# A change to a kernel

A Trainium2 kernel in raw Bass. Each change is traced through the code before it is run; then its result is given, and at the end why.

## The inputs

From the reference program:

~~~python
D_MODEL = 1024
BATCH = 1
SEQ = 256
DEPTH = 2
N_A_LAYERS = DEPTH // 2
N_B_LAYERS = DEPTH - N_A_LAYERS
LRU_WIDTH = 1280
LRU_BLOCK = 256
LRU_HEADS = LRU_WIDTH // LRU_BLOCK
CONV_WIDTH = 4
LRU_C = 8.0
N_HEADS = 8
N_KV_HEADS = 4
HEAD_DIM = 128
KV_GROUP = N_HEADS // N_KV_HEADS
MOBA_BLOCK = 256
MOBA_TOPK = 3
Q_CHUNK = 16
REL_BUCKETS = 32
REL_MAX_DIST = 128
D_FF = -(-8 * D_MODEL // (3 * 256)) * 256
RMS_EPS = 1e-6
NEG_INF = -1e30
N_META = 16
CHUNK = 128
PAD = CHUNK - N_META
EPS = 1e-6
CONV_A_WIDTH = D_MODEL
CONV_A_K = 3
SSD_HEAD_DIM = 64
SSD_HEADS = D_MODEL // SSD_HEAD_DIM
SSD_INNER = SSD_HEADS * SSD_HEAD_DIM
SSD_GROUPS = 4
SSD_STATE = 128
SSD_CONV_K = 4
SSD_CONV_DIM = SSD_INNER + 2 * SSD_GROUPS * SSD_STATE
RET_HEADS = 4
RET_QK_DIM = 256
RET_V_DIM = D_MODEL // RET_HEADS
RET_WIDTH = RET_HEADS * RET_V_DIM
ROPE_BASE = 10000.0
SB_HEADS = 8
SB_HEAD_DIM = D_MODEL // SB_HEADS
SB_WIDTH = SB_HEADS * SB_HEAD_DIM
N_BRANCH = 4
BRANCH_WIDTH = D_MODEL
def setup_inputs(seed=0):
    out = dict(first_inputs(seed))
    for name, value in second_inputs(seed + 1).items():
        if name != "x":
            out[name + "_2"] = value
    return out
def setup_inputs(seed=0):
    import zlib
    import numpy as np
    out = dict(_drawn_inputs(seed))
    spreads = {}
    factors = {'norm_mix': 4.208,
     'norm_ffn': 3.295,
     'lru_b_gates': 8.0,
     'kv_mod_b': 3.901,
     'kv_norm': 8.0,
     'ssd_conv_b_2': 2.855,
     'ssd_norm_2': 3.995,
     'norm_ffn_post_2': 3.164}
    for name, (base, spread) in spreads.items():
        noise = np.random.default_rng([zlib.crc32(name.encode()), seed]).standard_normal(out[name].shape)
        drawn = base * np.exp(spread * noise) if base else spread * noise
        out[name] = __import__('jax').numpy.asarray(drawn.astype(out[name].dtype))
    for name, factor in factors.items():
        out[name] = (out[name] * factor).astype(out[name].dtype)
    return out
~~~

## The kernel

This version passes the check below. Parts that the changes do not touch are left out, as marked.

~~~python
from collections import namedtuple
from contextlib import ExitStack
import numpy as np
import concourse.bass as bass
from concourse import mybir
F32 = mybir.dt.float32
F32R = mybir.dt.float32r
ALU = mybir.AluOpType
ACT = mybir.ActivationFunctionType
AX = mybir.AxisListType
P = 128
D = 1024
SEQ = 256
META = 16
TOK = META + SEQ
# ... lines 16 to 21 left out
BANKS = 4
NS = 8
HI_AHEAD = 6
LO_AHEAD = 5
KB = 8
KEYS = ((0, 128), (128, 128), (256, 16))
SEG = ((0, 0, 272), (272, 128, 144), (416, 256, 16))
PACK = 432
MOD_SECTIONS = 14
MOD_TILES = MOD_SECTIONS * DT8
MOD_FIRST = 2 * DT8
# ... lines 33 to 42 left out
PCOLS = _n
# ... lines 44 to 50 left out
BIASW = 384
Chunk = namedtuple("Chunk", "g t part at kb final slot gen cut")
class Phase:
    def __init__(self, name, kind, n, rhs="H", parts=(8,), off=0, T=TOK, l=0, t0=0, norm=None, lead=1, mods=0,
                 raw=0, raw_of=None, raw_rhs=None, plain=False, quiet=0):
        self.name, self.kind, self.n, self.parts, self.rhs = name, kind, n, parts, rhs
        self.off, self.T, self.l, self.t0, self.norm, self.lead, self.mods = off, T, l, t0, norm, lead, mods
        self.raw, self.raw_of, self.raw_rhs = raw, raw_of, raw_rhs
        self.plain, self.quiet = plain, quiet
        self.lead_in = 2 if raw_of in SHIFT else 0
        pair = kind in ("glu", "cx", "merge", "merge_split", "rotate")
        self.units = n // 2 if pair else n
        self.count = {s: self.units for s in SIGNALS.get(kind, ())}
        if raw and kind in ("act", "vtok", "conv_split") and name != "lru_y":
            self.count["gated"] = raw
        if raw and kind == "glu":
            self.count["gated"] = self.count["joined"] = raw // 2
    def order(self):
        if self.kind in ("merge", "merge_split"):
            return [(t, 0) for t in (0, 2, 4, 6, 1, 3, 5, 7)] + \
                [(4 * i + j, 0) for i in range(2, self.n // 4) for j in (0, 2, 1, 3)]
        if len(self.parts) > 1:
            return [(4 * i + j, q) for i in range(self.n // 4) for q in range(len(self.parts)) for j in range(4)]
        return [(t, 0) for t in range(self.n)]
    def groups(self):
        if self.kind in ("merge", "merge_split"):
            return [[x] for x in self.seq[:4]] + [self.seq[4:6], self.seq[6:8]] + [[x] for x in self.seq[8:]]
        return [self.seq[:self.lead]] + [[x] for x in self.seq[self.lead:]]
# ... lines 79 to 83 left out
def plan():
    seq = dict(off=META, T=SEQ)
    mix = dict(raw=10, raw_of="mix0", raw_rhs="HX", plain=True, **seq)
    ph = [Phase("lru_x", "conv_split", 10, mods=10, **mix),
          Phase("lru_gates", "gates", 10, "XC", (4,), mods=8, plain=True, **seq),
          Phase("lru_y", "act", 10, mods=6, **mix),
          Phase("lru_out", "resid", 8, "XC", (5, 5), norm="ffn0", mods=10, plain=True, **seq),
          Phase("ffn_up0", "glu", 44, lead=4, mods=34, quiet=8, raw=4, raw_of="ffn0", raw_rhs="RA", **seq),
          Phase("ffn_down0", "resid", 8, "F", (8, 8, 6), norm="kv", mods=20, **seq),
          Phase("kv_k", "act", 4, lead=4, raw=4, raw_of="kv", raw_rhs="H", **seq),
          Phase("kv_v", "vtok", 4, raw=4, raw_of="kv", raw_rhs="H", **seq),
          Phase("q", "act", 8, "Y", **seq),
          Phase("attn_out", "resid", 8, norm="ffn1", lead=4, **seq),
          Phase("ffn_up1", "glu", 44, lead=4, mods=8, raw=4, raw_of="ffn1", raw_rhs="RA", **seq),
# ... lines 98 to 110 stand in the diff
               Phase(f"mix_out{l}", "act", 8, "M", l=l, norm=f"post{l}", lead=4, **tail),
               Phase(f"ffn_up{2 + l}", "glu", 44, l=l, lead=4, raw=44, raw_of=f"fpre{l}", raw_rhs="H", **tail),
               Phase(f"ffn_down{2 + l}", "act", 8, "F", (8, 8, 6), l=l, norm=f"fpost{l}", **tail)]
    count = {s: 0 for s in ("mixed", "high", "low", "turned", "copied", "gated", "joined")}
    used, first, g, cut = [0] * BANKS, 0, 0, 0
    for p in ph:
# ... lines 117 to 120 left out
        tiles = list(dict.fromkeys(t for t, _ in p.order()))
# ... lines 122 to 136 left out
    at = MOD_FIRST
# ... lines 138 to 143 left out
    return ph
class Own:
# ... lines 146 to 150 left out
    def wait(self, ins=None, back=0):
        if ins is not None:
            self.mark(ins)
# ... lines 154 to 161 stand in the diff
    return buf[:, c:c + 1]
def two_layer_pair(nc, a, out):
    ph = plan()
    by = {p.name: p for p in ph}
    ctx = ExitStack()
    with ctx:
        base = nc.sbuf_base + 31 & ~31
        top = [base]
        def place(name, shape, dt=F32, at=None):
            size = int(np.prod(shape[1:])) * 4
            if at is None:
                at = top[0]
# ... lines 174 to 177 left out
        raw = place("raw", [P, NS, KB * P])
# ... lines 179 to 187 left out
        M = place("merged", [P, DT8, TOK])
# ... lines 189 to 191 left out
        RB = place("rel_bias", [32, 8], at=m_at + 4 * BIASW)
        CI = place("conv_in", [P, BANKS, TOK + 4])
        CO = place("conv_out", [P, BANKS, TOK])
        ACS = place("acs", [16, TOK])
        RSTD = place("rstd", [P, TOK])
        PV = place("params", [P, PCOLS])
        BR = place("bias_row", [8, BIASW], at=top[0])
        CS = place("consts", [P, CCOLS])
        ONES = place("ones", [P, P])
# ... lines 201 to 204 left out
        def tiles(name, shape, tile, dt=F32):
            return place(name, shape, dt, at=region + (int(tile * TOK) * 4 + 31 & ~31))
# ... lines 207 to 214 left out
        XC, YB = tiles("xc", [P, LT, SEQ], 0), tiles("y_branch", [P, LT, SEQ], 10)
        LA = tiles("lru_a", [P, LT, SEQ], 40)
        Yh, Yl = tiles("y_hi", [P, DT8, TOK], 0, F32R), tiles("y_lo", [P, DT8, TOK], 8, F32R)
        AK, AQ = tiles("a_k", [P, 4, SEQ], 16), tiles("a_q", [P, 8, SEQ], 20)
        AV = tiles("a_v", [P, 2, 512], 28)
        AL, APT = tiles("a_logits", [P, 2, 384], 32), tiles("a_probs_t", [P, 2, 384], 35)
        U = tiles("u", [P, DT8, TOK + 2], 16)
        XS, BC, Z = tiles("s_xs", [P, 8, TOK], 16), tiles("s_bc", [P, 8 * TOK], 24), tiles("s_z", [P, 8, TOK], 32)
        XT = tiles("s_xdt", [P, 3, D], 40)
        CB = tiles("s_cb", [P, 4, PACK], 0)
        SE = tiles("s_decay", [P, 3, PACK], 6.4)
        SQ, SR = tiles("s_squares", [P, 2, TOK], 11.3), tiles("s_roots", [P, 2, TOK], 13.4)
        YBh, YBl = tiles("yb_hi", [P, DT8, TOK], 16, F32R), tiles("yb_lo", [P, DT8, TOK], 32, F32R)
# ... lines 228 to 236 stand in the diff
        B = [ctx.enter_context(nc.psum_tensor(f"side{i}", [P, 512], F32)) for i in range(4)]
        def sem(name):
            return ctx.enter_context(nc.semaphore(name))
# ... lines 240 to 242 left out
        bank_free = [sem(f"bank_free{i}") for i in range(BANKS)]
        sig = {s: sem(s) for s in ("mixed", "high", "low", "turned", "copied", "gated", "joined")}
# ... lines 245 to 254 left out
        sp_u, sp_w, sp_ln = sem("sp_u"), sem("sp_w"), sem("sp_ln")
        side = {n: sem(n) for n in (
            "x_scale", "x_in", "x_shift", "lru_tapped", "gate_tanh", "gate_in", "gate_a", "gate_m2", "gate_sqrt",
# ... lines 258 to 264 stand in the diff
        stored, tapped, tail_clear, merged = sem("stored"), sem("tapped"), sem("tail_clear"), sem("merged")
        stat_no = {n: i for i, n in enumerate(["mix0", "ffn0", "kv", "ffn1", "pre0", "post0", "fpre0", "fpost0", "pre1",
                                               "post1", "fpre1", "fpost1"])}
        raw_first, at = {}, 0
        for n in ("ffn0", "kv", "ffn1", "pre0", "fpre0", "pre1", "fpre1"):
            raw_first[n] = at + (n in SHIFT or n == "pre0")
            at = raw_first[n] + DT8
# ... lines 272 to 278 left out
        suffix = CS[:, CCOL["suffix"]:CCOL["suffix"] + P]
        incl = CS[:, CCOL["incl"]:CCOL["incl"] + PACK]
        strict = CS[:, CCOL["strict"]:CCOL["strict"] + PACK]
        cos, sin = (CS[:, CCOL[n]:CCOL[n] + TOK] for n in ("cos", "sin"))
# ... lines 283 to 361 left out
        def _(pool):
            own = Own(pool, pool_own)
            def add_up(sem_, first, src, total, off, n, done):
                for k in range(1, DT8):
                    pool.wait_ge(sem_, first + k + 1)
                    before = src[:, 0, off:off + n] if k == 1 else total[:, 0:n]
                    ins = pool.tensor_tensor(total[:, 0:n], before, src[:, k, off:off + n], ALU.add)
# ... lines 369 to 381 left out
        def _(pe):
# ... lines 383 to 394 left out
            def gates(p, x):
# ... lines 396 to 400 left out
                for g in range(2):
                    for k in range(2):
                        last = plain(bank[s][:, g * SEQ:(g + 1) * SEQ], x, 2 * g + k, rhs_of["XC"],
                                     2 * (t // 2) + k, 0, SEQ, k == 0, k == 1)
                last.then_inc(chunk_done, 1)
            def group(p, xs, ready, seen, beside=None):
# ... lines 407 to 412 left out
                for k in range(max(x.kb for x in xs)):
                    if beside is not None and k in beside:
                        beside[k]()
                    for x in xs:
                        if k >= x.kb:
                            continue
                        raw = x.t < p.raw
# ... lines 420 to 434 left out
                        last = product(bank[p.bank[x.t]][:, 0:p.T + more], x, k, rhs, x.at + k, off - more, p.T + more,
# ... lines 436 to 438 left out
            def turn(p, t):
# ... lines 440 to 447 left out
                for i, (q, n) in enumerate(keys):
                    last = pe.transpose(b[0:n, i * P:(i + 1) * P], CO[:, s, q:q + n], ident)
                last.then_inc(sig["turned"], 1)
            def sum_up(name, n):
                pe.wait_ge(squares_added, stat_no[name])
                last = pe.matmul(B[0][:, 0:n], ONES[:, :], SUM1[:, 0:n], start=True, stop=True)
                if name == "pre0":
                    last = pe.matmul(B[1][:, 0:TOK], ONES[:, :], SUM2[:, 0:TOK], start=True, stop=True)
                last.then_inc(sum_done, 1)
            def attention():
# ... lines 458 to 463 left out
                def turn_probs(h):
# ... lines 465 to 467 left out
                    for i in range(3):
                        last = pe.transpose(B[2][:, i * P:(i + 1) * P], AL[:, h % 2, i * P:(i + 1) * P], ident)
                    last.then_inc(side["att_t"], 1)
# ... lines 471 to 478 left out
                def head(i):
                    if 2 <= i <= 9:
                        turn_probs(i - 2)
                    if i < 8:
                        pe.wait_ge(bank_free[by["q"].bank[i]], by["q"].use[i] + 1)
                        scores(i)
                    if i >= 3:
                        values(i - 3)
# ... lines 487 to 497 stand in the diff
                for n, (c, q0, m) in enumerate(SEG):
                    last = pe.matmul(b[:, q0:q0 + m], v[:, n, vcols], w[:, c:c + m], start=n == 0, stop=n == 2)
                return last
            def state_space(l):
                def turn_steps():
                    pe.wait_ge(side["dt_acs"], l + 1)
                    for i in range(2):
                        for n, (q, w) in enumerate(KEYS):
                            src = SD[0:16, 6, q:q + w] if i == 0 else ACS[0:16, q:q + w]
                            last = pe.transpose(B[0][0:w, 48 * i + 16 * n:48 * i + 16 * n + 16], src, CS[0:16, 0:16])
                    last.then_inc(side["dt_turned"], 1)
                def turn_x(m):
                    if m == 0:
                        pe.wait_ge(side["dt_cols"], l + 1)
                        pe.wait_ge(sig["high"], by[f"s_x{l}"].end["high"])
                    if m >= 3:
                        pe.wait_ge(side["x_scaled"], 6 * l + m - 2)
                    n, half = m // 2, m % 2
                    q, w = KEYS[n]
                    for j in range(4):
                        last = pe.transpose(B[1 + m % 3][0:w, j * P:(j + 1) * P], XS[:, 4 * half + j, q:q + w], ident)
                    last.then_inc(side["x_turned"], 1)
# ... lines 520 to 526 stand in the diff
                        turn_steps()
                    elif i < 4:
                        turn_x(2 * i - 2)
# ... lines 530 to 538 left out
                def sum_group(g):
# ... lines 540 to 542 left out
                    pe.matmul(B[3][:, 0:TOK], ONES[:, :], SQ[:, 0, :], start=True, stop=True).then_inc(side["y_sum"], 1)
                def head(i):
                    if 1 <= i <= 16:
                        outputs(i - 1)
                    if i >= 6 and i % 4 == 2:
                        sum_group((i - 6) // 4)
# ... lines 549 to 551 left out
                run(f"up_b{l}", (side["side_lo"], 8 + 24 * l),
                    beside=lambda t: head(16 + t // 2) if t in (0, 2, 4) else None)
            def retention(l):
# ... lines 555 to 569 left out
                def sum_head(h):
# ... lines 571 to 573 left out
                    pe.matmul(B[h % 2][:, 0:TOK], ONES[:, :], RSQ[:, 2 * h, :], start=True, stop=True).then_inc(side["y_sum"], 1)
                def beside(c):
# ... lines 576 to 582 left out
                run(f"r_g{l}", beside=beside)
                run(f"up_c{l}", (side["side_lo"], 16 + 24 * l), beside=lambda t: sum_head(2 + t // 2) if t in (0, 2) else None)
            def stick_breaking(l):
                p = by[f"b_kq{l}"]
                pe.wait_ge(sig["copied"], by[f"b_v{l}"].end["copied"] + 2)
                def scores(h):
                    for t in (2 * h, 2 * h + 1):
# ... lines 590 to 608 stand in the diff
                    if h:
                        pe.wait_ge(side["side_lo"], 24 + 24 * l + h)
                    weighted(B[3], BV, slice(h * P, (h + 1) * P), SW[:, h % 2]).then_inc(side["sb_o"], 1)
                def head(i):
                    if i < 8:
                        scores(i)
                    if 1 <= i <= 8:
                        suffix_sums(i - 1)
                    if i >= 2:
                        outputs(i - 2)
                run(p.name, beside=lambda c: head(c // 2 - 1) if c >= 2 and c % 2 == 0 else None)
                run(f"up_d{l}", (side["side_lo"], 24 + 24 * l), beside=lambda t: head(7 + t // 2) if t in (0, 2, 4) else None)
            def run(name, ready=None, beside=None, inside=None):
                p = by[name]
                seen = [0, 0]
                for i, xs in enumerate(p.groups()):
                    if p.kind == "gates":
                        gates(p, xs[0])
                    else:
                        first = i == 0 and p.raw and p.kind != "vtok" and not p.plain
                        early = first and p.raw_of in scale_no
                        if early:
                            inside = {2: lambda: sum_up(p.raw_of, p.T if p.raw_of in SHIFT else SEQ)}
                        group(p, xs, ready, seen, inside if i == 0 else None)
                        if first and not early:
                            sum_up(p.raw_of, p.T)
                    for x in xs:
                        if beside is not None:
                            beside(x.t)
                        if p.kind == "vtok" and x.t:
                            turn(p, x.t - 1)
                if p.kind == "vtok":
                    turn(p, p.n - 1)
                if p.norm in x_no:
                    sum_up(p.norm, p.T)
# ... lines 644 to 648 left out
            for k in range(DT8):
                pe.wait_ge(squares, k + 1)
                last = pe.matmul(B[0][:, 0:SEQ], ONES[:, :], S8[:, k, META:], start=k == 0, stop=k == DT8 - 1)
# ... lines 652 to 684 left out
        def _(act):
# ... lines 686 to 700 left out
            def convolved(p, t, s):
                act.wait_ge(sig["mixed"], p.base["mixed"] + t + 1)
                dst = XS if p.t0 == 0 else BC
                act.activation(flat(dst, t, 0, p.T), CO[:, s, 0:p.T], ACT.Silu).then_inc(sig["high"], 1)
            def tile(p, x):
# ... lines 706 to 737 left out
                if p.kind == "vtok" and p.raw:
                    act.wait_ge(bank_free[s], free)
# ... lines 740 to 742 left out
                elif p.kind == "vtok":
                    if t == 0:
                        act.wait_ge(merged, 16 * p.l + (8 if p.name.startswith("r_v") else 16))
                    act.wait_ge(chunk_done, done)
                    act.wait_ge(sig["copied"], p.base["copied"] + t + 1)
                    act.copy(CO[:, s, 0:p.T], bank[s][:, 0:p.T]).then_inc(bank_free[s], 1)
                if p.kind == "act" and p.raw:
                    act.wait_ge(bank_free[s], free)
                    act.activation(AK[:, t, :], CO[:, s, 0:p.T], ACT.Identity, bias=col(SM, shift_col[p.name] + t))\
                        .then_inc(sig["gated"], 1)
                elif p.kind == "act":
                    act.wait_ge(chunk_done, done)
                    to = t
                    if p.name.startswith("b_kq"):
# ... lines 757 to 763 stand in the diff
                        func, scale = ACT.Identity, col(PV, PCOL[post_weight[p.norm[:-1]]] + 8 * p.l + t)
                    act.activation(flat(dst, to, off, p.T), bank[s][:, 0:p.T], func, scale=scale)\
                        .then_inc(bank_free[s], 1)
                if p.kind == "cx":
                    cut()
                    return
                if p.kind == "glu" and t < p.raw:
                    if t % 2 == 0:
                        act.wait_ge(bank_free[s], free)
                        bias = col(SM, shift_col[p.name] + t) if p.lead_in else 0.0
                        act.activation(CI[:, s, 3:3 + p.T], CO[:, s, 0:p.T], ACT.Silu, bias=bias).then_inc(sig["gated"], 1)
                        cut()
                    else:
                        cut()
                        act.wait_ge(sig["joined"], p.base["joined"] + t // 2 + 1)
                        act.copy(flat(Fh, t // 2, p.off, p.T), CO[:, s - 1, 0:p.T]).then_inc(sig["high"], 1)
# ... lines 780 to 782 left out
                if p.kind in ("glu", "merge", "merge_split") and t % 2 == 0:
                    func = {"glu": ACT.Silu}.get(p.kind, ACT.Sigmoid)
                    act.wait_ge(chunk_done, done)
                    if merge and t >= 8:
                        act.wait_ge(bank_free[p.bank[t - 7]], p.use[t - 7] + 1)
                    if p.name.startswith("up_a") and t == 0:
                        act.wait_ge(sig["low"], by[f"a_b{p.l}"].end["low"])
                    act.activation(CI[:, c, 3:3 + p.T], bank[s][:, 0:p.T], func).then_inc(bank_free[s], 1)
                if p.kind in ("glu", "merge", "merge_split") and t % 2:
                    q = t // 2
                    cut()
                    act.wait_ge(bank_free[s], free)
                    if p.kind == "glu":
                        act.copy(flat(Fh, q, p.off, p.T), CO[:, c, 0:p.T]).then_inc(sig["high"], 1)
                    if p.kind == "merge_split":
                        act.wait_ge(sig["mixed"], p.base["mixed"] + q + 1)
                        act.copy(flat(Mh, q, p.off, p.T), CO[:, c, 0:p.T]).then_inc(sig["high"], 1)
                    return
                if p.kind == "conv_gate":
# ... lines 802 to 808 stand in the diff
                    act.activation(SD[:, 0, :], bank[s][0:16, 0:TOK], ACT.Identity,
                                   bias=SM[0:16, EAL + 2 * p.l:EAL + 2 * p.l + 1]).then_inc(bank_free[s], 1)
                    cut()
                    act.activation(SM[0:16, EA + p.l:EA + p.l + 1], SM[0:16, EAL + 2 * p.l + 1:EAL + 2 * p.l + 2], ACT.Exp)
                    return
                if p.kind == "gates":
# ... lines 815 to 819 left out
                    act.activation(S8[:, t % 8, 0:SEQ], bank[s][:, SEQ:], ACT.Sigmoid, bias=PV[:, c + LT:c + LT + 1])\
                        .then_inc(bank_free[s], 1)
                    cut()
                    act.wait_ge(bank_free[s], free)
                    dst = M2[:, t, :] if t < 8 else CO[:, t - 8, 0:SEQ]
                    act.activation(dst, LA[:, t, :], ACT.Tanh, scale=SM[:, SPT + t:SPT + t + 1]).then_inc(side["gate_tanh"], 1)
# ... lines 826 to 860 left out
            def run(name, beside=None):
                p = by[name]
                if p.norm:
                    log_exp()
                if p.kind in tables:
                    table(tables[p.kind])
                elif p.name in acts and acts[p.name][1] is ACT.Silu:
                    table("silu_and_others")
                for x in p.seq:
                    tile(p, x)
                    if beside is not None:
                        beside(x.t)
# ... lines 873 to 934 left out
            def attention():
# ... lines 936 to 949 left out
                def head(i):
                    if i < 8:
                        exps(i)
                    if 2 <= i <= 9:
                        take_probs(i - 2)
                    if i >= 3:
                        act.wait_ge(side["att_o"], i - 2)
                        act.copy(Hh[:, i - 3, META:], B[3][:, 0:SEQ]).then_inc(side["side_hi"], 1)
# ... lines 958 to 960 left out
            def state_space(l):
                def head(i):
                    if i < 16:
                        if i >= 3:
                            act.wait_ge(side["head_y"], 16 * l + i - 2)
                        if i == 0:
                            act.wait_ge(side["dt_cols"], l + 1)
                            act.wait_ge(side["acs_low"], 16 * (l + 1))
                        if i == 8:
                            act.wait_ge(side["acs_high"], 16 * (l + 1))
                        rows = S8[:, i, :] if i < 8 else AB[:, i - 8, :]
                        for n, (c, q0, w) in enumerate(SEG):
                            ins = act.activation(SE[:, i % 3, c:c + w], rows[:, q0:q0 + w], ACT.Relu, scale=-1.0,
                                                 bias=col(SM, ATC + 16 * n + i))
                        own.wait(ins)
                        act.activation(SE[:, i % 3, :], SE[:, i % 3, :], ACT.Exp, scale=-1.0).then_inc(side["decay_exp"], 1)
                    if i >= 5 and i % 4 == 1:
                        g = (i - 5) // 4
                        act.wait_ge(side["y_gated"], 4 * l + g + 1)
                        if g:
                            act.wait_ge(side["y_sum"], 8 * l + g)
                        act.activation(SQ[:, :, :], S8[:, 2 * g:2 * g + 2, :], ACT.Square).then_inc(side["y_squared"], 1)
                    if i >= 7 and i % 4 == 3:
                        g = (i - 7) // 4
                        if g >= 2:
                            act.wait_ge(side["y32"], 16 * l + 2 * (g - 1))
                        inverse_root(B[3][:, 0:TOK], SR[:, g % 2, :], 1.0 / 256, side["y_sum"], 8 * l + g + 1, side["y_rstd"])
                    if i >= 8 and i % 4 == 0:
                        halves(16 * l, YBh, (i - 8) // 2)
# ... lines 990 to 1010 left out
            def stick_breaking(l):
# ... lines 1012 to 1022 left out
                def head(i):
                    if i < 8:
                        soft(i)
                    if 1 <= i <= 8:
                        act.wait_ge(side["sb_logw"], 8 * l + i)
                        act.activation(SW[:, (i - 1) % 2, :], SW[:, (i - 1) % 2, :], ACT.Exp).then_inc(side["sb_we"], 1)
                    if i >= 2:
                        act.wait_ge(side["sb_o"], 8 * l + i - 1)
                        act.copy(Yh[:, i - 2, :], B[3][:, 0:TOK]).then_inc(side["side_hi"], 1)
# ... lines 1032 to 1102 left out
        def _(dve):
            own = Own(dve, vec_own)
            tt, ts, stt = dve.tensor_tensor, dve.tensor_scalar, dve.scalar_tensor_tensor
            def low(dst, src, high):
                return tt(dst, src, high.bitcast(F32), ALU.subtract)
# ... lines 1108 to 1125 left out
            def tile(p, x, mods):
# ... lines 1127 to 1147 left out
                if p.kind == "conv_silu":
                    at = t + p.t0
                    w0 = PCOL["ssd_conv_w"] + 64 * p.l
# ... lines 1151 to 1166 left out
                if p.kind == "resid":
# ... lines 1168 to 1171 left out
                    stt(xr, bank[s][:, 0:SEQ], col(MOD, resid_gate[p.name] + t), xr, ALU.mult, ALU.add)\
                        .then_inc(bank_free[s], 1)
                q = t // 2
                c4 = q % BANKS if p.kind in ("merge", "merge_split") else p.bank[t - t % 2]
                if p.kind in ("glu", "merge", "merge_split") and t % 2 and t >= p.raw:
                    dve.wait_ge(chunk_done, done)
                    dve.wait_ge(bank_free[p.bank[t - 1]], p.use[t - 1] + 1)
                    f = CI[:, c4, 3:3 + T]
                    if p.name in ("up_a0", "up_a1"):
                        dst = flat(M, q, p.off, T)
                    else:
                        dst = CO[:, c4, 0:T]
                    tt(dst, f, bank[s][:, 0:T], ALU.mult).then_inc(bank_free[s], 1)
                    if p.kind in ("merge", "merge_split") and not p.name.startswith("up_a"):
                        dve.wait_ge(bank_free[s], p.use[t] + 1)
                        m = flat(M, q, p.off, T)
                        if p.kind == "merge":
                            tt(m, m, dst, ALU.add).then_inc(merged, 1)
                        else:
# ... lines 1191 to 1219 stand in the diff
                        tt(XC[:, u, :], XC[:, u, :], S8[:, u % 8, 0:SEQ], ALU.mult).then_inc(side["gate_in"], 1)
                if p.norm and t == p.n - 1:
                    if p.kind == "resid":
# ... lines 1223 to 1230 left out
                if p.kind in ("glu", "merge_split") and t % 2:
                    dve.wait_ge(sig["high"], p.base["high"] + q + 1)
                    h, l_ = (Fh, Fl) if p.kind == "glu" else (Mh, Ml)
                    low(flat(l_, q, p.off, T), CO[:, c4, 0:T], flat(h, q, p.off, T)).then_inc(sig["low"], 1)
# ... lines 1235 to 1268 left out
            def out_of_root(p, x):
# ... lines 1270 to 1277 left out
                dst = YB[:, t, :] if p.name == "lru_y" else CO[:, s, 0:T]
                if p.kind == "vtok" or p.kind == "cx" and t % 2 == 0:
                    dst = CI[:, s, 3:3 + T]
                tt(dst, ps, root, ALU.mult).then_inc(bank_free[s], 1)
                if p.kind in ("glu", "cx") and t % 2:
# ... lines 1283 to 1288 left out
                    if p.lead_in:
                        stt(CO[:, s - 1, 0:T], dst, SM[:, c:c + 1], f, ALU.add, ALU.mult).then_inc(sig["joined"], 1)
                    else:
                        tt(CO[:, s - 1, 0:T], dst, f, ALU.mult).then_inc(sig["joined"], 1)
            def take_values(p, t):
# ... lines 1294 to 1300 left out
                if V is RV and t % 2:
                    h = t // 2
                    v, m = RV[:, :, 256 * h:256 * h + 256], SM[:, VM + 3 * h:VM + 3 * h + 3]
                    dve.wait_ge(sig["copied"], p.base["copied"] + t + 3)
# ... lines 1305 to 1313 stand in the diff
            def h_tile(name, k, off, n, hi=Hh, lo=Hl):
                if k < DT8:
                    rstd = RSTD[:, off:off + n] if name == "pre0" else RSTD[:, 0:n]
                    stt(S8[:, k, off:off + n], X[:, k, off:off + n], scale_col(name, k), rstd, ALU.mult, ALU.mult)\
# ... lines 1318 to 1320 left out
            def low_h(name, k, off, n, hi, lo):
                dve.wait_ge(h_hi, 8 * split_no[name] + k + 1)
                if name in SHIFT:
                    c = SHIFT[name] + k
                    stt(lo[:, k, off:off + n], S8[:, k, off:off + n], MOD[:, c:c + 1], hi[:, k, off:off + n].bitcast(F32),
                        ALU.add, ALU.subtract).then_inc(h_lo, 1)
                else:
                    low(lo[:, k, 0:off + n], S8[:, k, 0:off + n], hi[:, k, 0:off + n]).then_inc(h_lo, 1)
            def mod_scale(name, g):
                c = SHIFT[name] + 8
                own.wait(stt(SM[:, GS:GS + 8], MOD[:, c:c + 8], 1.0, PV[:, g:g + 8], ALU.add, ALU.mult))
# ... lines 1332 to 1358 left out
            def recurrence_beside(name):
# ... lines 1360 to 1368 left out
                def beside(c):
# ... lines 1370 to 1382 left out
            def attention():
# ... lines 1384 to 1402 left out
                def head(i):
                    if i < 8:
                        logits(i)
                    if 1 <= i <= 8:
                        probs(i - 1)
                    if i >= 3:
                        h = i - 3
                        dve.wait_ge(side["side_hi"], h + 1)
                        low(Hl[:, h, META:], B[3][:, 0:SEQ], Hh[:, h, META:]).then_inc(side["side_lo"], 1)
# ... lines 1412 to 1414 left out
            def step_sizes(l):
                softplus(SD[:, 0, :], SD[:, 1, :], SD[:, 2, :], SD[:, 3, :], SD[:, 4, :], SD[:, 5, :], SD[:, 6, :], 2 + l)
                own.wait(ts(SD[:, 5, :], SD[:, 6, :], SM[0:16, EA + l:EA + l + 1], -1.0, ALU.mult, ALU.mult))
                dve.tensor_tensor_scan(ACS[:, :], ONES[0:16, 0:1].to_broadcast([16, TOK]), SD[:, 5, :], 0.0,
                                       ALU.mult, ALU.add).then_inc(side["dt_acs"], 1)
            def state_space(l):
                def take_steps():
                    dve.wait_ge(side["dt_turned"], l + 1)
# ... lines 1423 to 1425 left out
                    dve.tensor_copy(SM[0:16, ATC + 32:ATC + 48], B[0][0:16, 80:96]).then_inc(side["dt_cols"], 1)
                    dve.wait_ge(side["dt_cols"], l + 1)
                def scale_x(m):
                    n, half = m // 2, m % 2
                    w = KEYS[n][1]
                    dve.wait_ge(side["x_turned"], 6 * l + m + 1)
                    step_size = SM[0:w, DTT + 16 * n + 8 * half:DTT + 16 * n + 8 * half + 8]
# ... lines 1433 to 1444 stand in the diff
                    elif i == 4:
                        for g in range(4):
                            mask_scores(g)
                        dve.wait_ge(side["cb_masked"], 4 * l + 4)
# ... lines 1449 to 1463 left out
                def add_group(g):
                    dve.wait_ge(side["y_squared"], 4 * l + g + 1)
                    tt(SQ[:, 0, :], SQ[:, 0, :], SQ[:, 1, :], ALU.add).then_inc(side["y_sq"], 1)
# ... lines 1467 to 1472 left out
                def head(i):
                    if i < 16:
                        mix(i)
                    if i >= 3 and i % 2 and i <= 17:
                        take((i - 3) // 2)
                    if i >= 5 and i % 4 == 1 and i <= 17:
                        gate((i - 5) // 4)
                        add_group((i - 5) // 4)
                    if i >= 7 and i % 4 == 3:
                        scale((i - 7) // 4)
                    if i >= 8 and i % 4 == 0:
                        for t in ((i - 8) // 2, (i - 8) // 2 + 1):
# ... lines 1485 to 1492 stand in the diff
                dve.wait_ge(side["side_hi"], before + t + 1)
                low(lo[:, t, :], S8[:, t, :], hi[:, t, :]).then_inc(side["side_lo"], 1)
            def retention(l):
                p = by[f"r_g{l}"]
                def mask(h):
# ... lines 1498 to 1500 left out
                    c = CCOL["decay"] + h * PACK
                    tt(RP[:, h % 2, :], B[h % 2][:, 0:PACK], CS[:, c:c + PACK], ALU.mult).then_inc(side["ret_p"], 1)
                def gate(h):
                    dve.wait_ge(side["ret_copy"], 8 * l + 2 * h + 2)
                    tt(RSQ[:, 2 * h, :], RSQ[:, 2 * h, :], RSQ[:, 2 * h + 1, :], ALU.add).then_inc(side["y_sq"], 1)
                    for t in (2 * h, 2 * h + 1):
                        dve.wait_ge(bank_free[p.bank[t]], p.use[t] + 1)
                    y = S8[:, 2 * h:2 * h + 2, :]
                    own.mark(tt(y, y, RG[:, 2 * h:2 * h + 2, :], ALU.mult))
                def beside(c):
                    if c in (0, 2, 4, 5):
                        mask((0, 2, 4, 5).index(c))
                    if c in (4, 5, 6):
                        gate((4, 5, 6).index(c))
                run(p.name, beside=beside)
                gate(3)
                own.wait()
                for h in range(4):
                    dve.wait_ge(side["y_rstd"], 8 * l + 4 + h + 1)
                    for t in (2 * h, 2 * h + 1):
                        tt(S8[:, t, :], S8[:, t, :], RRT[:, h, :], ALU.mult).then_inc(side["y32"], 1)
                        if t:
                            low_side(16 + 24 * l, t - 1, Yh, Yl)
                low_side(16 + 24 * l, 7, Yh, Yl)
            def stick_breaking(l):
                def head(i):
                    n8 = 8 * l + i
                    if i < 8:
                        b = i % 2
                        dve.wait_ge(side["sb_soft"], n8 + 1)
                        if i >= 2:
                            dve.wait_ge(side["sb_r"], n8 - 1)
                        own.wait(stt(SS[:, b, :], ZS[:, b, :], 0.0, SA[:, b, :], ALU.max, ALU.add))
                        tt(SS[:, b, :], SS[:, b, :], strict, ALU.mult).then_inc(side["sb_sp"], 1)
                    if 1 <= i <= 8:
                        b = (i - 1) % 2
                        dve.wait_ge(side["sb_r"], n8)
                        if i >= 3:
                            dve.wait_ge(side["sb_o"], n8 - 2)
                        own.wait(tt(SW[:, b, :], ZS[:, b, :], B[2][:, 0:PACK], ALU.subtract))
                        ts(SW[:, b, :], SW[:, b, :], 0.0, None, ALU.min).then_inc(side["sb_logw"], 1)
                        dve.wait_ge(side["sb_we"], n8)
                        tt(SW[:, b, :], SW[:, b, :], strict, ALU.mult).then_inc(side["sb_w"], 1)
                    if i >= 2:
                        h = i - 2
                        dve.wait_ge(side["side_hi"], 24 + 24 * l + h + 1)
                        low(Yl[:, h, :], B[3][:, 0:TOK], Yh[:, h, :]).then_inc(side["side_lo"], 1)
# ... lines 1548 to 1610 left out
            def beside_cx(l):
                def first(t):
                    if l == 0 and t == 3:
                        tt(S8[:, :, 0:META], META8[:, :, :], RSTD[:, 0:META].unsqueeze(1).to_broadcast([P, DT8, META]), ALU.mult)
                    if 4 <= t <= 12:
                        h_tile(f"pre{l}", t - 4, 0 if l else META, TOK if l else SEQ)
                    if l == 0 and t >= 12:
                        if t == 12:
                            dve.wait_ge(root1_ready, 1)
                        for k in (2 * t - 24, 2 * t - 23):
                            c = PCOL["final_norm"] + k
                            own.mark(stt(X[:, k, META:], X[:, k, META:], PV[:, c:c + 1], R1[:, :], ALU.mult, ALU.mult))
                return first
# ... lines 1624 to 1630 stand in the diff
                    dve.wait_ge(bank_free[s], by[f"a_cx{l}"].bank_end[s])
                run(f"a_b{l}")
                run(f"up_a{l}")
                run(f"dt{l}")
                step_sizes(l)
                run(f"s_x{l}")
                run(f"s_bc{l}")
# ... lines 1638 to 1642 left out
                dve.wait_ge(tail_clear, 3 * l + 2)
                run(f"r_v{l}")
                retention(l)
# ... lines 1646 to 1652 stand in the diff
                run(f"mix_out{l}")
                new_x(f"post{l}", f"fpre{l}", off, n)
                run(f"ffn_up{2 + l}")
                run(f"ffn_down{2 + l}")
                new_x(f"fpost{l}", None if l else "pre1", off, n)
def chunks(w, kb=8):
    k, m = w.shape
# ... lines 1660 to 1663 left out
def constants():
# ... lines 1665 to 1668 left out
    for (c, q0, w), (k0, kn) in zip(SEG, KEYS):
        key, query = k0 + np.arange(kn)[:, None], q0 + np.arange(w)[None, :]
        cs[:kn, CCOL["incl"] + c:CCOL["incl"] + c + w] = key <= query
        cs[:kn, CCOL["strict"] + c:CCOL["strict"] + c + w] = key < query
        for h in range(4):
            at = CCOL["decay"] + h * PACK + c
# ... lines 1675 to 1688 left out
def layout(i):
# ... lines 1690 to 1720 left out
    for l in range(2):
        w, at = f["w_in_2"][l], [0]
# ... lines 1723 to 1752 left out
~~~

## The check

Each version is built for the chip and then run in the instruction-level simulator with its race detector on. The run must end, and the outputs must be finite and agree with the reference within bounds. A version can fail by a data race, a semaphore race, a deadlock, NaN or inf, wrong values, a read of memory that it has not written, or a refusal by the build. The simulator fills memory that was never written with NaN and refuses most reads of bytes that still belong to an earlier tile.

## Change 1, to the kernel above

~~~diff
--- before.py
+++ after.py
@@ -98,13 +98,13 @@
           Phase("ffn_down1", "resid", 8, "F", (8, 8, 6), norm="pre0", **seq)]
     for l in range(2):
         tail = seq if l else {}
-        ph += [Phase(f"a_cx{l}", "cx", 16, l=l, lead=4, raw=16, raw_of=f"pre{l}", raw_rhs="RB"), Phase(f"a_b{l}", "conv_gate", 8, l=l),
+        ph += [Phase(f"a_cx{l}", "cx", 16, l=l, lead=4, raw=16, raw_of=f"pre{l}", raw_rhs="RB"), Phase(f"a_b{l}", "conv_gate", 8, l=l, **tail),
                Phase(f"up_a{l}", "merge", 16, "HY", l=l, **tail),
                Phase(f"dt{l}", "dt", 1, l=l), Phase(f"s_x{l}", "conv_silu", 8, l=l),
-               Phase(f"s_bc{l}", "conv_silu", 8, l=l, t0=8), Phase(f"s_z{l}", "act", 8, l=l),
-               Phase(f"r_q{l}", "rotate", 8, l=l), Phase(f"r_k{l}", "rotate", 8, l=l),
+               Phase(f"s_bc{l}", "conv_silu", 8, l=l, t0=8), Phase(f"s_z{l}", "act", 8, l=l, **tail),
+               Phase(f"r_q{l}", "rotate", 8, l=l, **tail), Phase(f"r_k{l}", "rotate", 8, l=l),
                Phase(f"up_b{l}", "merge", 16, "HB", l=l, **tail),
-               Phase(f"r_v{l}", "vtok", 8, l=l), Phase(f"r_g{l}", "act", 8, l=l),
+               Phase(f"r_v{l}", "vtok", 8, l=l), Phase(f"r_g{l}", "act", 8, l=l, **tail),
                Phase(f"up_c{l}", "merge", 16, "HY", l=l, **tail),
                Phase(f"b_v{l}", "vtok", 8, l=l), Phase(f"b_kq{l}", "act", 16, l=l),
                Phase(f"up_d{l}", "merge_split", 16, "HY", l=l, **tail),
@@ -154,8 +154,7 @@
         self.eng.wait_ge(self.sem, self.n - back)
 def flat(buf, t, off, n):
     if len(buf.shape) == 2:
-        pitch = 384 if buf.shape[1] == 8 * 384 else TOK
-        at = t * pitch + off
+        at = t * TOK + off
         return buf[:, at:at + n]
     return buf[:, t, off:off + n]
 def col(buf, c):
@@ -228,9 +227,9 @@
         AB = tiles("acs_rows", [P, 8, TOK], 24)
         SD = tiles("s_dt", [16, 7, TOK], 6.4)
         RSQ, RRT = tiles("r_squares", [P, 8, TOK], 43.2), tiles("r_roots", [P, 4, TOK], 39.2)
-        RQ, RK = tiles("r_q", [P, 8 * TOK], 51.3), tiles("r_k", [P, 8 * TOK + P - 16], 59.3)
+        RQ, RK = tiles("r_q", [P, 8 * TOK], 51.3), tiles("r_k", [P, 8 * TOK], 59.3)
         RV, RG, RP = tiles("r_v", [P, 3, D], 16), tiles("r_g", [P, 8, TOK], 28), tiles("r_p", [P, 2, PACK], 36)
-        BK, BV, BQ = tiles("b_k", [P, 8 * 384], 16), tiles("b_v", [P, 3, D], 28), tiles("b_q", [P, 8 * TOK], 40)
+        BK, BV, BQ = tiles("b_k", [P, 8 * TOK], 16), tiles("b_v", [P, 3, D], 28), tiles("b_q", [P, 8 * TOK], 40)
         ZS, SA, SS, SW = (tiles(n, [P, 2, PACK], 48 + 4 * i) for i, n in enumerate(("b_z", "b_a", "b_s", "b_w")))
         Mh, Ml = tiles("m_hi", [P, DT8, TOK], 16, F32R), tiles("m_lo", [P, DT8, TOK], 24, F32R)
         bank = [ctx.enter_context(nc.psum_tensor(f"stream{i}", [P, 512], F32)) for i in range(BANKS)]
@@ -258,7 +257,7 @@
             "lru_gelu", "lru_y32",
             "bias_sum", "bias_row", "bias_out", "att_s", "att_max", "att_exp", "att_p", "att_t", "att_pt",
             "att_o", "side_hi", "side_lo",
-            "dt_acs", "acs_out", "acs_low", "acs_high", "dt_turned", "dt_cols", "x_turned", "x_scaled", "cb_done", "cb_masked",
+            "dt_acs", "acs_out", "acs_low", "acs_high", "dt_turned", "dt_cols", "x_turned", "x_scaled", "cb_done", "cb_masked", "rows_clear",
             "decay_exp", "decay_mix", "head_y", "y_taken", "y_gated", "y_squared", "y_sq", "y_sum", "y_rstd", "y32",
             "v_centered", "ret_s", "ret_p", "ret_y", "ret_copy", "sb_s", "sb_z", "sb_soft", "sb_sp", "sb_r",
             "sb_logw", "sb_w", "sb_we", "sb_o")}
@@ -487,11 +486,12 @@
                 run("q", split("mix1"), beside=lambda c: head(c - 1) if c else None)
                 run("attn_out", (side["side_lo"], 0),
                     inside={2: lambda: head(7), 3: lambda: head(8), 4: lambda: head(9), 5: lambda: head(10)})
-            def packed_scores(b, key, kt, q, qt, tiles=1, pitch=TOK):
+            def packed_scores(b, key, kt, q, qt, tiles=1):
                 for n, (c, q0, w) in enumerate(SEG):
+                    m = KEYS[n][1]
                     for i in range(tiles):
-                        at = pitch * (kt + i) + n * P
-                        last = pe.matmul(b[:, c:c + w], key[:, at:at + P], q[:, TOK * (qt + i) + q0:TOK * (qt + i) + q0 + w],
+                        at = TOK * (kt + i) + n * P
+                        last = pe.matmul(b[0:m, c:c + w], key[:, at:at + m], q[:, TOK * (qt + i) + q0:TOK * (qt + i) + q0 + w],
                                          start=i == 0, stop=i == tiles - 1)
                 return last
             def weighted(b, v, vcols, w):
@@ -520,7 +520,7 @@
                 def group_scores(g):
                     if g == 0:
                         pe.wait_ge(sig["high"], by[f"s_bc{l}"].end["high"])
-                    pe.wait_ge(side["x_scaled"], 6 * l + (4, 4, 5, 6)[g])
+                    pe.wait_ge(side["rows_clear"], 4 * l + g + 1)
                     packed_scores(B[g], BC, g, BC, 4 + g).then_inc(side["cb_done"], 1)
                 def front(i):
                     if i == 0:
@@ -590,19 +590,17 @@
                         pe.wait_ge(bank_free[p.bank[t]], p.use[t] + 1)
                     if h >= 2:
                         pe.wait_ge(side["sb_z"], 8 * l + h - 1)
-                    packed_scores(B[h % 2], BK, h, BQ, h, pitch=384).then_inc(side["sb_s"], 1)
+                    packed_scores(B[h % 2], BK, h, BQ, h).then_inc(side["sb_s"], 1)
                 def suffix_sums(h):
                     pe.wait_ge(side["sb_sp"], 8 * l + h + 1)
                     if h:
                         pe.wait_ge(side["sb_logw"], 8 * l + h)
                     S = SS[:, h % 2]
                     b = B[2]
-                    pe.matmul(b[:, 0:272], suffix, S[:, 0:272], start=True, stop=False)
+                    pe.matmul(b[:, 0:PACK], suffix, S[:, 0:PACK], start=True, stop=False)
                     pe.matmul(b[:, P:272], ONES[:, :], S[:, 272:416], start=False, stop=False)
-                    pe.matmul(b[:, 256:272], ONES[:, :], S[:, 416:432], start=False, stop=True)
-                    pe.matmul(b[:, 272:416], suffix, S[:, 272:416], start=True, stop=False)
-                    pe.matmul(b[:, 400:416], ONES[:, :], S[:, 416:432], start=False, stop=True)
-                    pe.matmul(b[:, 416:432], suffix, S[:, 416:432], start=True, stop=True)\
+                    both = b[:, P:416].rearrange("p (a n) -> p a n", a=2)[:, :, P:]
+                    pe.matmul(both, ONES[:, :], S[:, 416:432].unsqueeze(1).to_broadcast([P, 2, 16]), start=False, stop=True)\
                         .then_inc(side["sb_r"], 1)
                 def outputs(h):
                     pe.wait_ge(side["sb_w"], 8 * l + h + 1)
@@ -757,7 +755,7 @@
                         dst, func, scale, to = (BQ if t % 2 else BK), ACT.Copy, (P ** -0.5 if t % 2 else 1.0), t // 2
                     else:
                         dst, func, scale = acts[p.name]
-                    off = p.off if dst is M else 0
+                    off = p.off if dst is M or dst is Z or dst is RG else 0
                     if p.norm:
                         act.activation(flat(S8, t, off, p.T), bank[s][:, 0:p.T], ACT.Square).then_inc(squares, 1)
                     if p.norm:
@@ -802,7 +800,7 @@
                     act.wait_ge(chunk_done, done)
                     cut()
                     act.wait_ge(bank_free[s], free)
-                    act.copy(flat(Yh, t, 0, p.T), CI[:, s, 3:3 + p.T]).then_inc(sig["high"], 1)
+                    act.copy(flat(Yh, t, p.off, p.T), CI[:, s, 3:3 + p.T]).then_inc(sig["high"], 1)
                     return
                 if p.kind == "dt":
                     act.wait_ge(chunk_done, done)
@@ -1191,29 +1189,30 @@
                             tt(dst, m, dst, ALU.add).then_inc(sig["mixed"], 1)
                 if p.kind == "conv_gate":
                     w0 = PCOL["conv_a"] + 24 * p.l
-                    own.wait(ts(CO[:, s, 0:T], flat(U, t, 0, T), col(PV, w0 + t), None, ALU.mult))
+                    own.wait(ts(CO[:, s, 0:T], flat(U, t, p.off, T), col(PV, w0 + t), None, ALU.mult))
                     for j in (1, 2):
-                        own.wait(stt(CO[:, s, 0:T], flat(U, t, j, T), col(PV, w0 + 8 * j + t), CO[:, s, 0:T],
+                        own.wait(stt(CO[:, s, 0:T], flat(U, t, p.off + j, T), col(PV, w0 + 8 * j + t), CO[:, s, 0:T],
                                      ALU.mult, ALU.add))
                     dve.wait_ge(chunk_done, done)
                     tt(CI[:, s, 3:3 + T], CO[:, s, 0:T], bank[s][:, 0:T], ALU.mult).then_inc(bank_free[s], 1)
                     cut()
                     dve.wait_ge(sig["high"], p.base["high"] + t + 1)
-                    low(flat(Yl, t, 0, T), CI[:, s, 3:3 + T], flat(Yh, t, 0, T)).then_inc(sig["low"], 1)
+                    low(flat(Yl, t, p.off, T), CI[:, s, 3:3 + T], flat(Yh, t, p.off, T)).then_inc(sig["low"], 1)
                     return
                 if p.kind == "rotate" and t % 2:
                     e = s - 1
                     dve.wait_ge(chunk_done, done)
                     p1, p2 = bank[e][:, 0:T], bank[s][:, 0:T]
                     t1, t2, t3, t4 = CO[:, e, 0:T], CO[:, s, 0:T], CI[:, e, 3:3 + T], CI[:, s, 3:3 + T]
-                    tt(t1, p1, cos, ALU.mult)
-                    tt(t3, p1, sin, ALU.mult).then_inc(bank_free[e], 1)
-                    tt(t2, p2, sin, ALU.mult)
-                    tt(t4, p2, cos, ALU.mult).then_inc(bank_free[s], 1)
+                    c, d = cos[:, p.off:p.off + T], sin[:, p.off:p.off + T]
+                    tt(t1, p1, c, ALU.mult)
+                    tt(t3, p1, d, ALU.mult).then_inc(bank_free[e], 1)
+                    tt(t2, p2, d, ALU.mult)
+                    tt(t4, p2, c, ALU.mult).then_inc(bank_free[s], 1)
                     dve.wait_ge(bank_free[s], p.use[t] + 1)
                     dst = RQ if p.name.startswith("r_q") else RK
-                    tt(flat(dst, 2 * q, 0, T), t1, t2, ALU.subtract)
-                    tt(flat(dst, 2 * q + 1, 0, T), t3, t4, ALU.add).then_inc(sig["mixed"], 1)
+                    tt(flat(dst, 2 * q, p.off, T), t1, t2, ALU.subtract)
+                    tt(flat(dst, 2 * q + 1, p.off, T), t3, t4, ALU.add).then_inc(sig["mixed"], 1)
                 if p.kind == "gates" and t % 2:
                     dve.wait_ge(bank_free[s], p.use[t] + 1)
                     for u in (t - 1, t):
@@ -1305,9 +1304,11 @@
                     own.wait(dve.tensor_reduce(m, v, AX.X, ALU.add))
                     stt(v, m.unsqueeze(2).to_broadcast([P, 3, 256]), -1.0 / 256, v, ALU.mult, ALU.add)\
                         .then_inc(side["v_centered"], 1)
-            def run(name, beside=None):
+            def run(name, beside=None, ahead=None):
                 p = by[name]
                 for x, mods in zip(p.seq, p.mod_tiles):
+                    if ahead is not None:
+                        ahead(x.t)
                     tile(p, x, mods)
                     if beside is not None:
                         beside(x.t)
@@ -1433,12 +1434,18 @@
                     tt(XT[0:w, n, 512 * half:512 * half + 512].rearrange("p (h d) -> p h d", d=64),
                        B[1 + m % 3][0:w, :].rearrange("p (h d) -> p h d", d=64),
                        step_size.unsqueeze(2).to_broadcast([w, 8, 64]), ALU.mult).then_inc(side["x_scaled"], 1)
+                    if m >= 3:
+                        dve.wait_ge(side["x_scaled"], 6 * l + m + 1)
+                        clear(m - 2)
+                def clear(b):
+                    dve.memset(B[b][:, SEG[2][0]:PACK], 0.0).then_inc(side["rows_clear"], 1)
                 def mask_scores(g):
                     dve.wait_ge(side["cb_done"], 4 * l + g + 1)
                     tt(CB[:, g, :], B[g][:, 0:PACK], incl, ALU.mult).then_inc(side["cb_masked"], 1)
                 def front(i):
                     if i == 0:
                         take_steps()
+                        clear(0)
                     elif i < 4:
                         scale_x(2 * i - 2)
                         scale_x(2 * i - 1)
@@ -1485,8 +1492,8 @@
                             low_side(8 + 24 * l, t, YBh, YBl)
                 run(f"s_z{l}", beside=lambda c: front(c - 3) if c >= 3 else None)
                 taken(f"s_z{l}")
-                run(f"r_q{l}", beside=lambda c: head(c))
-                run(f"r_k{l}", beside=lambda c: head(8 + c))
+                run(f"r_q{l}", ahead=lambda c: head(c))
+                run(f"r_k{l}", ahead=lambda c: head(8 + c))
                 for i in range(16, 21):
                     head(i)
             def low_side(before, t, hi, lo):
@@ -1624,7 +1631,6 @@
             for l in range(2):
                 off, n = (META, SEQ) if l else (0, TOK)
                 dve.memset(U[:, :, 0:2], 0.0)
-                dve.memset(RK[:, 8 * TOK:], 0.0)
                 run(f"a_cx{l}", beside=beside_cx(l))
                 own.wait()
                 for s in range(BANKS):
@@ -1646,7 +1652,6 @@
                 run(f"up_c{l}")
                 dve.memset(BV[:, 2, :], 0.0).then_inc(tail_clear, 1)
                 dve.wait_ge(tail_clear, 3 * l + 3)
-                dve.memset(BK[:, :].rearrange("p (a n) -> p a n", a=8)[:, :, TOK:], 0.0)
                 run(f"b_v{l}")
                 stick_breaking(l)
                 run(f"up_d{l}")
~~~

### Trace

1. The hunks in order:
 - The plan gives `**tail` to a_b, s_z, r_q and r_g, so for l=1 they have off=16, T=256.
 - `flat` loses the 384 pitch.
 - RK shrinks to 8*TOK and BK to 8*TOK.
 - New semaphore `rows_clear`.
 - `packed_scores` writes only `b[0:m]`, with m = 128, 128, 16.
 - `group_scores` waits on `rows_clear` in place of `x_scaled`.
 - `suffix_sums` becomes three matmuls on B[2].
 - ACT offsets the Z, RG and Yh writes.
 - DVE offsets U, Yl and the rotate outputs.
 - `run` gains `ahead`.
 - `clear` memsets B[b][:, 416:432].
 - r_q and r_k call `head` ahead of the tile.
 - The RK and BK pad memsets go.

2. a_b at l=1. Does the convolution still align? U has TOK+2 columns with a two-column lead. Output token n takes U[n+j], j = 0..2. With off 16, `flat(U, t, p.off + j, T)` reads 16..271, 17..272 and 18..273, the last inside 274. a_cx keeps the full T, so all of U is written. Yh and Yl get 16..271, and up_a at l=1 has off=16, so their columns 0..15 are not consumed there. CI uses 3:3 + T and bank 0:256 on both sides. Aligned.

3. Columns 0..15 of Z, RG and RQ at l=1 are now not written by their phases. Are they unwritten bytes?
 - RQ (tiles 51.3 to 59.3), Z (32 to 40) and RG (28 to 36) were filled in full at l=0 under those names. Later overlaps (YBl, BV, ZS, SA, SS) put ordinary numbers there. So no NaN fill survives.
 - Are the values used? Query columns are independent: garbage query q of RQ reaches only score column q, output column q, and that column's square sum. up_b, up_c and up_d at l=1 take off=16. RK stays full, so keys 0..15 are right.
 - Could the stale numbers overflow? They are activations of ordinary size, and a norm divides the result.
 - Ordering: those writers belong to earlier phases, which completed before many later waits. RG tiles 4..7 overlap YBl, which DVE itself wrote.

4. The rotate slices: `cos[:, p.off:p.off + T]` is 16..271 for r_q at l=1 and 0..271 for r_k and at l=0, matching bank columns 0:T and destination offset p.off. Position stays absolute.

5. `packed_scores`. Segments n = 0, 1, 2 write columns 0:272, 272:416, 416:432 on 128, 128, 16 partitions. Key offsets are TOK*(kt+i)+128n; for n=2, 256..271, within the tile, so the pads are no longer read. BK at pitch 272 agrees with `flat` and its new shape. Each segment's start flag clears bits in its bank and quadrants; earlier segments are already complete and are not added to afterwards.
 Rows 16..127 of columns 416:432 are now left alone, so each reader must find finite bytes there.
 - State space: memset first (step 6), then multiplied by `incl`, filled only in `cs[:kn]`.
 - Retention: B[0] and B[1] were cleared in the same layer; whatever stands there is finite. The decay rows past 16 masked next-tile keys before, since the old RK pitch of 272 read 128 columns from 256.
 - Stick breaking: the logits pass to ZS, a softplus and `strict`, which zeroes those rows. SW is limited by `min` 0 before Exp, then times `strict`. BV's rows there are zeroed too. The softplus body is in lines left out, but its finite input is small.

6. `clear` and `rows_clear`. Per layer: `clear(0)` in front(0), then `clear(m - 2)` for m = 3, 4, 5, giving b = 1, 2, 3. Counts 4l+1 to 4l+4 match group g's wait of 4l+g+1; group 0 at l=1 waits for 5.
 Is each bank idle at its memset? B[0]: `take_steps` waits dt_turned, copies, waits dt_cols, then clears. B[1] receives turn_x(0) and turn_x(3); `scale_x(3)` reads it and `wait_ge(side["x_scaled"], 6 * l + m + 1)` stands before the memset. m=4 uses 1+4%3 = 2 and m=5 uses 3, the banks cleared. PE's next write to each bank is the group score, which waits. The dropped waits 4, 5, 6 for g = 1, 2, 3 follow through the DVE wait on the same values. Group 0's old wait of 4 concerned no B[0] reader later than dt_cols.
 A VectorE fp32 memset in PSUM is legal, and the Trainium skill's PSUM page says such writes leave the accumulate bits alone; group matmuls start fresh.

7. Can `rows_clear` deadlock? DVE front(0..3) needs only turn_steps and turn_x(0..5), which PE issues in front(0..3). Even with group 0 issued early, clear(0) needs just turn_steps. No cycle.

8. `suffix_sums`. First matmul: columns 0:432, 432 fp32, within a bank, start. Second: ONES by S[272:416] into 128:272, 144 columns. `both`: 128..415 split as 2×144, last 16 of each: 256..271 and 400..415. The old third and fifth products targeted exactly those from S[416:432]. Column 416:432 gets only suffix, as before. The one start matmul itself writes columns 0:432, so bits are set there for the adds, by the rule of the PSUM page. The semaphore sits on the last matmul; matmuls complete in order per that page. The zero-step moving operand is a read, with no repeated write address.

9. `ahead`. DVE head(i) now precedes tile i. Does it await PE work needing tile i?
 - head(3): take(0) needs heads 0 and 1, PE head(2), after group 2, whose bank s_z freed.
 - head(5): take(1) needs PE head(4), after group 4, bank of t=0, freed by tile 1, already issued.
 - head(7): `scale` needs y_rstd, from y_sum of PE head(6), after group 6, needing t=2's bank, freed by tile 3.
 - head(8): side_hi from ACT head(8), needing head_y of PE head(6), after group 6, bank of t=2: tile 3.
 - head(15): PE head(14) follows r_k group 6, needing tile 3 of r_k.
 Generally tiles through i-4 suffice, and i-1 are issued. The visible ACT tile code has no rotate branch, and DVE alone increments both bank_free counters. PE's exact placement is partly in lines left out; nothing printed forms a cycle.
 Buffers: SQ, SR, CB and SE do not overlap RQ or RK. XT ends at byte 55808 of the region, before RQ.

10. Weighing: no fault remains. The riskiest new access is the full-partition read of columns 416:432 after a 16-row score write; `dve.memset(B[b][:, SEG[2][0]:PACK], 0.0)` and the zero rows of the masks close it. The next risk is the stale columns at l=1, closed by off=16 in the merges. The forecast is a pass, with some doubt over the lines left out.

Verdict before the run: it passes the check (chance of passing: 80 in 100).

### Result

The version read memory that it had not written, or went out of bounds.

~~~text
RuntimeError: Attempt to read data for sbuf tensor s_z_99 (id: 56) accessed memory that's potentially conflicting with
  - f_lo_74 (line 175, 
~~~

## Trying a fix

The message refuses a read of `s_z`, because bytes in it still belong to `f_lo`; the cut text gives id 56 to `s_z_99` and source line 175 to `f_lo_74`. Layer 0's feed-forward leaves `f_lo` over Z. With `**tail`, s_z at l=1 writes only columns 16..271 of each tile, so columns 0..15 keep that owner. The full-width gate, likely in left-out DVE lines, reads them. Ordinary stale values do not satisfy the ownership check. RG has the same gap before `RG[:, 2 * h:2 * h + 2, :]`, and RQ before `packed_scores`, whose first segment starts at query 0. Each buffer's layer-1 prefix needs an owned, finite write. Doing that on DVE, after the earlier users and before the phase, keeps the narrower phases. Ones also avoid a root of an all-zero column.

~~~diff
--- before.py
+++ after.py
@@ -1493,4 +1493,6 @@
                 run(f"s_z{l}", beside=lambda c: front(c - 3) if c >= 3 else None)
                 taken(f"s_z{l}")
+                if l:
+                    own.wait(dve.memset(RQ[:, :].rearrange("p (a n) -> p a n", a=8)[:, :, 0:META], 1.0))
                 run(f"r_q{l}", ahead=lambda c: head(c))
                 run(f"r_k{l}", ahead=lambda c: head(8 + c))
@@ -1640,4 +1642,6 @@
                 run(f"dt{l}")
                 step_sizes(l)
+                if l:
+                    own.wait(dve.memset(Z[:, :, 0:META], 1.0))
                 run(f"s_x{l}")
                 run(f"s_bc{l}")
@@ -1648,4 +1652,6 @@
                 dve.memset(RV[:, 2, :], 0.0).then_inc(tail_clear, 1)
                 dve.wait_ge(tail_clear, 3 * l + 2)
+                if l:
+                    own.wait(dve.memset(RG[:, :, 0:META], 1.0))
                 run(f"r_v{l}")
                 retention(l)
~~~

The three fills give columns 0..15 of Z, RQ and RG to their current buffers at l=1, with completion waits before the phases. No buffer grows and no shared count changes. Outputs start at column 16, so the ones do not reach them. The remaining risks are a left-out user of these bytes at the fill, another unwritten prefix, and the placement of `ahead`. A pass is more likely than not. Chance of passing: 68 in 100.

The patched version passed the check.

The pass confirms that the three fills together end the refusal; the patched version was not run on a chip. The output stays as before, so they quiet the check. They keep the narrower phases but add three memsets and DVE waits. "needs an owned, finite write" is too strong: narrowing the readers would do. The Z reader, the place of `f_lo` and the root of zero rest on left-out lines. The RQ and RG fills were not tested alone.

## Why change 1 failed

The rule comes from the check's text: most reads of bytes that still belong to an earlier tile are refused, whatever becomes of the values. Before the change the phases that write Z, RQ and RG ran over all 272 columns in both layers, so every byte read from these three was the buffer's own. On a chip the stale columns would be finite and stay in query columns 0..15, which the merges skip; the printed code points to the checker alone objecting.

The trace in hindsight. Step 3 found the place and closed it wrongly: "So no NaN fill survives". It tested for never-written bytes and for effect on the result, but not the second half of the check, on bytes of an earlier tile. Its own list of overlapping buffers was the evidence of a refusal, though it left out `f_lo`, the one that the message names. RG shows this in print: at l=1 RG (28 to 36) is written from column 16, `YBl` (32 to 40) was written earlier in that layer over RG's tiles 4..7, and `tt(y, y, RG[:, 2 * h:2 * h + 2, :], ALU.mult)` reads all 272 columns.

Step 10 repeats the error: off=16 in the merges keeps the values out of the result but does not stop the reads. Step 3 also lists ZS as an overlap; it ends near 51.2 tiles, before RQ at 51.3, and starts at 48, after Z and RG, so it touches none of the three. SA and SS do overlap RQ.

To carry over. When a phase is narrowed to part of a buffer that shares its bytes with others, look for readers that still take the full width. Under this check, most reads of stale bytes of another tile fail even where their values never reach an output.
